# A change to a kernel

A Trainium2 kernel in raw Bass for eight cores. Each change is traced through the code before it is run; then its result is given, and at the end why.

## The inputs

From the reference program:

~~~python
D_MODEL = 1024
BATCH = 1
SEQ = 1024
DEPTH = 1
DEC_BATCH = 1
DEC_SEQ = 64
PAST_LEN = 1024
CHUNK = 64
HEAD_DIM = 64
N_HEADS = (D_MODEL // 2) // HEAD_DIM
ATT_DIM = N_HEADS * HEAD_DIM
CONV_DIM = D_MODEL // 2
CONV_W = 3
MIX_DIM = ATT_DIM + CONV_DIM
IN_DIM = 4 * ATT_DIM + N_HEADS + 4 * CONV_DIM
SPLIT_POINTS = (ATT_DIM, 2 * ATT_DIM, 3 * ATT_DIM, 4 * ATT_DIM, 4 * ATT_DIM + N_HEADS,
                4 * ATT_DIM + N_HEADS + CONV_DIM, 4 * ATT_DIM + N_HEADS + 2 * CONV_DIM,
                4 * ATT_DIM + N_HEADS + 3 * CONV_DIM)
Q_BLOCK = 128
ATTN_SCALE = HEAD_DIM ** -0.5
EPS = 1e-6
NEG = -1e30
kernel_name = "fox_shortconv_parallel_hybrid_step"
_drawn_inputs = setup_inputs
def setup_inputs(seed: int = 0) -> dict:
    key = jax.random.key(seed)
    ks = jax.random.split(key, 16)
    f32 = jnp.float32
    x_prompt = jax.random.normal(ks[0], (BATCH, SEQ, D_MODEL), f32)
    x_sample = jax.random.normal(ks[1], (DEC_BATCH, DEC_SEQ, D_MODEL), f32)
    cache_k = jax.random.normal(ks[2], (DEPTH, DEC_BATCH, PAST_LEN, N_HEADS, HEAD_DIM), f32)
    cache_v = jax.random.normal(ks[3], (DEPTH, DEC_BATCH, PAST_LEN, N_HEADS, HEAD_DIM), f32)
    cache_logf = jax.nn.log_sigmoid(3.0 + jax.random.normal(ks[4], (DEPTH, DEC_BATCH, PAST_LEN, N_HEADS), f32))
    state_conv = 0.5 * jax.random.normal(ks[5], (DEPTH, DEC_BATCH, CONV_W - 1, CONV_DIM), f32)
    norm_g = 1.0 + 0.01 * jax.random.normal(ks[6], (DEPTH, D_MODEL), f32)
    w_in = jax.random.normal(ks[7], (DEPTH, D_MODEL, IN_DIM), f32) * D_MODEL ** -0.5
    b_f = jax.random.uniform(ks[8], (DEPTH, N_HEADS), f32, minval=1.0, maxval=6.0)
    q_norm_g = 1.0 + 0.01 * jax.random.normal(ks[9], (DEPTH, HEAD_DIM), f32)
    k_norm_g = 1.0 + 0.01 * jax.random.normal(ks[10], (DEPTH, HEAD_DIM), f32)
    conv_w = jax.random.normal(ks[11], (DEPTH, CONV_W, CONV_DIM), f32) * CONV_W ** -0.5
    att_out_g = 1.0 + 0.01 * jax.random.normal(ks[12], (DEPTH, ATT_DIM), f32)
    conv_out_g = 1.0 + 0.01 * jax.random.normal(ks[13], (DEPTH, CONV_DIM), f32)
    w_out = jax.random.normal(ks[14], (DEPTH, MIX_DIM, D_MODEL), f32) * (0.5 * MIX_DIM ** -0.5)
    return {"x_prompt": x_prompt, "x_sample": x_sample, "cache_k": cache_k, "cache_v": cache_v,
            "cache_logf": cache_logf, "state_conv": state_conv, "norm_g": norm_g, "w_in": w_in,
            "b_f": b_f, "q_norm_g": q_norm_g, "k_norm_g": k_norm_g, "conv_w": conv_w,
            "att_out_g": att_out_g, "conv_out_g": conv_out_g, "w_out": w_out}
def setup_inputs(seed=0):
    import zlib
    import numpy as np
    out = dict(_drawn_inputs(seed))
    spreads = {}
    factors = {'cache_logf': 27.115,
     'state_conv': 9.285,
     'norm_g': 3.817,
     'q_norm_g': 8.0,
     'k_norm_g': 5.107,
     'att_out_g': 64.0,
     'conv_out_g': 64.0}
    for name, (base, spread) in spreads.items():
        noise = np.random.default_rng([zlib.crc32(name.encode()), seed]).standard_normal(out[name].shape)
        drawn = base * np.exp(spread * noise) if base else spread * noise
        out[name] = __import__('jax').numpy.asarray(drawn.astype(out[name].dtype))
    for name, factor in factors.items():
        out[name] = (out[name] * factor).astype(out[name].dtype)
    return out
~~~

## The kernel

This version passes the check below. Parts that the changes do not touch are left out, as marked.

~~~python
from contextlib import ExitStack
import concourse.bass as bass
from concourse import mybir
ALU = mybir.AluOpType
ACT = mybir.ActivationFunctionType
AX = mybir.AxisListType.X
F32 = mybir.dt.float32
F32R = mybir.dt.float32r
BF16 = mybir.dt.bfloat16
NCORES = 8
P = 128
DM = 1024
KD = DM // P
NH = 8
HD = 64
AD = NH * HD
CD = 512
CJ = CD // P
SEQ = 1024
NS = 64
QS = 10
PAST = 1024
PB = SEQ // P
OWN = PB - 1
NT = PB
NEW = PB
NB = 2 * PB + 1
EPS = 1e-6
HALO = 2
YC = P + QS
UC = P + HALO + QS
OC = HALO + UC
S0 = P
KVF = 2 * AD + NH
# ... lines 35 to 37 left out
V_C = AD - V_B
NOWN = 24
KINDS = [("q", j) for j in range(CJ)] + [(k, j) for j in range(CJ) for k in "ChB"] + [("g", j) for j in range(CJ)] + [
# ... lines 41 to 44 left out
for _name, _n in (("gx", KD), ("gq", 1), ("gk", 1), ("gk_row", HD), ("ga_g", CJ), ("gc_g", CJ), ("tap", CJ * 3), ("past", CJ * 2),
                  ("b_bc", NH), ("vis", NB), ("bias", NB)):
    SMALL[_name] = (sum(n for _, n in SMALL.values()), _n)
NSMALL = sum(n for _, n in SMALL.values())
TILES = list(range(PB))
XK = 2
W_FIRST = CHUNKS[0][1]
HALVES = [(slice(0, HD), slice(HD, P)), (slice(HD, P), slice(0, HD))]
WARM = 12
QUAD = 32
# ... lines 55 to 58 left out
def build(nc, x_tiles, x_rows, x_own, w_kvf, w_blocks, small, squares, masks, cached_kt, cached_v,
          cached_lf, y_t, k_own, v_own, lf_own, k_new, v_new, lf_new, last_u):
    ctx = ExitStack()
    with ctx:
        LIMIT = 229368
        def region(first, end=LIMIT):
            spot = [first]
            def put(name, shape, dt):
                size = 2 if dt == BF16 else 4
                for n in shape[1:]:
                    size *= n
                t = nc.alloc_sbuf_tensor_at(name, shape, dt, offset=spot[0])
                spot[0] += (size + 31) // 32 * 32
                assert spot[0] <= end, (name, spot[0], end)
                return t
            return put, spot
        put, spot = region(16512)
# ... lines 76 to 82 left out
        sel_s = put("sel_s", [P, P], F32R)
# ... lines 84 to 110 left out
        own_at = spot[0]
        scratch = put("scratch", [P, KD * OC], F32)
        own_sq = scratch[:, :].rearrange("p (k n) -> p k n", k=KD)
        q_f = scratch[:, 0:CJ * YC].rearrange("p (j n) -> p j n", j=CJ)
        q_sq = scratch[:, CJ * YC:2 * CJ * YC].rearrange("p (j n) -> p j n", j=CJ)
        gates, _ = region(own_at, spot[0])
        gc = gates("gc", [P, CJ, YC], F32)
        ga = gates("ga", [P, CJ, YC], F32)
        z_at = spot[0]
        z = put("z", [P, CJ, YC], F32)
        masks_f = region(z_at, spot[0])[0]("masks_f", [P, MASKS], F32)
        z_inv = put("z_inv", [P, YC], F32)
        conv_at = spot[0]
        z_sq = put("z_sq", [P, CJ, YC], F32)
        conv, _ = region(conv_at, spot[0])
# ... lines 126 to 128 left out
        a_sq = region(conv_at, spot[0])[0]("a_sq", [P, CJ, YC], F32)
        qp_hi = put("qp_hi", [P, NH, P], F32R)
        qp_lo = put("qp_lo", [P, NH, P], F32R)
        qs = put("qs", [P, CJ, QUAD], F32)
        kt = put("kt", [P, NH, SEQ], F32R)
        kt_new = put("kt_new", [P, CJ, NS], F32)
        v_at = spot[0]
        v_sb = put("v_sb", [P, NT, AD], F32)
        k_fresh = region(v_at + K_NEW_IN * AD * 4, v_at + PB * AD * 4)[0]("k_fresh", [NS, AD], F32)
        keys_at = spot[0]
        k_sq = put("k_sq", [P, AD], F32)
        kn = put("kn", [P, 2, AD], F32)
        keys_end = spot[0]
        w_raw = put("w_raw", [P, RAW, KVF], F32)
        ring_at = spot[0]
        ring = put("ring", [P, SLOTS - RAW, KD * P], F32)
        early, _ = region(ring_at + KD * P * 4, spot[0])
        xr1 = early("xr1", [P, KD * P], F32)
        xo = early("xo", [P, KD, OC], F32)
        first = spot[0]
        put, spot = region(first)
        x_at = first + 2 * KD * KVF * 4
        w_hi = put("w_hi", [P, KD, KVF], F32R)
        w_lo = put("w_lo", [P, KD, KVF], F32R)
        xh = put("xh", [P, 2, KD * 2 * P], F32R)
        xr0 = put("xr0", [P, KD * P], F32)
        xt = put("xt", [P, DM], F32)
# ... lines 156 to 162 stand in the diff
        before = put("before", [P, NB, NH], F32)
        neg_c = put("neg_c", [P, NB, NH], F32)
        neg_c2 = put("neg_c2", [P, NB, NH, 2], F32)
        p_s = put("p_s", [P, PAST + NS], F32)
        sums_end = spot[0]
        pt_s = put("pt_s", [P, PB + 1, P], F32)
        prob = put("prob", [P, 2, SEQ], F32)
        pt = put("pt", [P, 2, PB, 2, P], F32)
        assert spot[0] <= x_at + KD * 2 * P * 4
        o_s = put("o_s", [P, P], F32)
        att_t = put("att_t", [P, CJ, YC], F32)
        a_inv = put("a_inv", [P, YC], F32)
# ... lines 175 to 181 stand in the diff
        ps = ctx.enter_context(nc.psum_tensor("ps", [P, 8, 512], F32))
        sem = lambda name: ctx.enter_context(nc.semaphore(name))
        consts_loaded = sem("consts_loaded")
        small_loaded = sem("small_loaded")
        x_first_loaded = [sem("x_first_loaded_0"), sem("x_first_loaded_1")]
        x_loaded = [sem("x_loaded_0"), sem("x_loaded_1")]
        xt_loaded = sem("xt_loaded")
        xo_loaded = sem("xo_loaded")
        raw_loaded = [sem(f"raw_loaded_{i}") for i in range(RAW)]
        block_loaded = [sem(f"block_loaded_{i}") for i in range(SLOTS)]
        cache_k_loaded = [sem("cache_k_loaded_0"), sem("cache_k_loaded_1")]
# ... lines 193 to 198 stand in the diff
        u_stored = sem("u_stored")
        y_stored = sem("y_stored")
        consts_made = sem("consts_made")
        pads_made = sem("pads_made")
        dve_chain = sem("dve_chain")
        w_first_high = sem("w_first_high")
        w_first_low = sem("w_first_low")
        x_first_high = sem("x_first_high")
        x_first_low = sem("x_first_low")
        x_high_made = sem("x_high_made")
        x_low_made = sem("x_low_made")
        x_squared = sem("x_squared")
        x_rooted = sem("x_rooted")
        x_inverted = sem("x_inverted")
        w_high_made = sem("w_high_made")
# ... lines 214 to 222 left out
        kt_low_made = sem("kt_low_made")
# ... lines 224 to 233 left out
        q_squared = sem("q_squared")
        q_summed = sem("q_summed")
        q_rooted = sem("q_rooted")
        q_scaled = sem("q_scaled")
        q_high_made = sem("q_high_made")
        q_ready = sem("q_ready")
        u_kept = sem("u_kept")
        z_squared = sem("z_squared")
        z_summed = sem("z_summed")
        z_rooted = sem("z_rooted")
        z_normed = sem("z_normed")
        gates_made = sem("gates_made")
        z_gated = sem("z_gated")
        f_step = sem("f_step")
        lf_made = sem("lf_made")
# ... lines 249 to 254 stand in the diff
        c_taken_dve = sem("c_taken_dve")
        scored = sem("scored")
        max_made = sem("max_made")
        exp_made = sem("exp_made")
        p_scaled = sem("p_scaled")
        p_turned = sem("p_turned")
        p_taken_dve = sem("p_taken_dve")
        p_taken_act = sem("p_taken_act")
        sample_den_made = sem("sample_den_made")
        sample_p_taken = sem("sample_p_taken")
        sample_weighed = sem("sample_weighed")
        o_taken = sem("o_taken")
        o_turned = sem("o_turned")
        sample_put = sem("sample_put")
        weighed = sem("weighed")
# ... lines 270 to 295 left out
            return NOWN + OUT_ITEMS.index((branch, n // 2))
        def block_ready(b):
            return block_loaded[slot(b)], 16 * ((b + RAW) // SLOTS + (slot(b) >= RAW))
        def block_used(b):
            if b < NOWN:
                return block_made, b + 1
            branch, m = OUT_ITEMS[b - NOWN]
            return (out_z_made if branch == "z" else out_a_made), 2 * m + 2
        def own_cols(kind):
            return slice(0, OC) if kind in "Ch" else slice(HALO, HALO + YC)
        def score_bank(i):
            return 3 if i % 2 else 0
        Z_BANKS = [2, 2, 2, 2, 0, 1, 2, 3]
        A_BANKS = [0, 1, 2, 3, 4, 5, 0, 1]
        def x_view(p):
# ... lines 311 to 316 stand in the diff
            dve = C_GROUPS[g][3]
            return (c_taken_dve if dve else c_taken_act), sum(C_GROUPS[n][3] == dve for n in range(g + 1))
        program = ctx.enter_context(nc.Block())
        @program.sync
        def _(sp):
            def load_x(p):
                t = TILES[p]
                if p >= 2:
                    sp.wait_ge(x_low_made, p if p > 2 else 1)
                sp.dma_start(x_raw(p), x_tiles[t]).then_inc(x_loaded[p % 2], 16)
            def load_x_part(p, k0, k1, loaded):
                sp.dma_start(x_raw(p)[:, k0:k1, :], x_tiles[TILES[p]][:, k0:k1, :]).then_inc(loaded, 16)
            def load_xt(p):
                t = TILES[p]
                if p:
                    sp.wait_ge(x_squared, p)
                sp.dma_start(xt[:, :], x_rows[t * P:(t + 1) * P, :]).then_inc(xt_loaded, 16)
            def load_w(k):
                if k >= RAW:
                    sp.wait_ge(w_low_made, k - RAW + 1)
                sp.dma_start(w_raw[:, k % RAW, :], w_kvf[:, k, :]).then_inc(raw_loaded[k % RAW], 16)
            def load_block(b):
                i = slot(b)
                if b >= SLOTS:
                    sp.wait_ge(*block_used(b - SLOTS))
                elif i < RAW:
                    sp.wait_ge(w_low_made, KD)
                elif i == RAW + 1:
                    sp.wait_ge(x_low_made, 2)
# ... lines 346 to 351 stand in the diff
            load_x_part(1, 0, XK, x_first_loaded[1])
            load_w(1)
            load_x_part(0, XK, KD, x_loaded[0])
            load_w(2)
            load_x_part(1, XK, KD, x_loaded[1])
            load_w(3)
            sp.dma_start(xo[:, :, :], x_own).then_inc(xo_loaded, 16)
            load_w(4)
            sp.dma_start(squares_f[:, :], squares).then_inc(consts_loaded, 16)
            sp.dma_start(masks_f[:, :], masks).then_inc(consts_loaded, 16)
            load_w(5)
            load_xt(0)
            load_w(6)
            load_w(7)
            load_block(0)
# ... lines 367 to 380 left out
                if p == 3:
                    sp.wait_ge(k_gained, 1)
                    sp.dma_start(k_new, k_fresh[:, :]).then_inc(k_stored, 16)
                    sp.wait_ge(vf_taken, 1)
                    sp.dma_start(v_new, v_sb[0:NS, 0, :]).then_inc(v_stored, 16)
            for b in range(3 * LAST - 1, NOWN):
                load_block(b)
            sp.wait_ge(chunk_made, 3 * LAST)
            sp.wait_ge(x_low_made, NT)
            sp.wait_ge(x_squared, NT)
            for half in (1, 0):
                cols = slice(half * 512, (half + 1) * 512)
                sp.dma_start(ckt[:, :, cols], cached_kt[:, :, cols]).then_inc(cache_k_loaded[half], 16)
            for b in range(NOWN, NOWN + 2):
                load_block(b)
# ... lines 396 to 401 stand in the diff
            sp.dma_start(v_own, v_sb[:, OWN, :]).then_inc(v_stored, 16)
            load_block(NOWN + 3)
            sp.dma_start(y_out[:, :, :], x_own[:, :, HALO:HALO + YC]).then_inc(residual_loaded, 16)
            sp.wait_ge(u_kept, 2 * CJ)
            sp.dma_start(last_u, u_last[:, :, :]).then_inc(u_stored, 16)
# ... lines 407 to 412 stand in the diff
                sp.wait_ge(y_made, min(j + 2, NOUT - 1))
                if j + 2 == NOUT:
                    sp.wait_ge(y_last_made, 1)
                sp.dma_start(y_t[:, j:j + 2, :], y_out[:, j:j + 2, :]).then_inc(y_stored, 16)
            sp.wait_ge(k_stored, 32)
            sp.wait_ge(v_stored, 32)
            sp.wait_ge(lf_stored, 32)
            sp.wait_ge(u_stored, 16)
            sp.wait_ge(y_stored, 16 * NOUT // 2)
        @program.scalar
        def _(act):
            def x_high(p):
                act.wait_ge(x_loaded[p % 2], 16 * (p // 2 + 1))
                if p >= 2:
                    act.wait_ge(chunk_made, 3 * (p - 1))
# ... lines 428 to 452 left out
            def square_b(p):
# ... lines 454 to 456 left out
                act.activation(k_sq[:, K_A:AD], bank[:, 0:K_B], ACT.Square).then_inc(k_squared, 1)
# ... lines 458 to 461 left out
            def k_root(p):
# ... lines 463 to 465 left out
                act.activation(k_rms[:, t, :], k_ss[:, t, :], ACT.Sqrt, scale=1.0 / HD, bias=k_eps[:, t:t + 1]).then_inc(k_rooted, 1)
            def take_vf(p):
# ... lines 468 to 471 left out
                act.activation(v_sb[:, t, V_B:AD], bank[:, 0:V_C], ACT.Copy, scale=x_inv[:, t:t + 1])
                act.activation(fx[:, t, :], bank[:, V_C:V_C + NH], ACT.Copy, scale=x_inv[:, t:t + 1]).then_inc(vf_taken, 1)
            def kt_high(p):
# ... lines 475 to 479 left out
                for odd, (r, _) in enumerate(HALVES):
                    ins = act.copy(kt[r, odd:NH:2, t * P:(t + 1) * P], bank[r])
                ins.then_inc(kt_high_made, 1)
# ... lines 483 to 514 left out
            for p in range(2, LAST):
# ... lines 516 to 518 left out
                if p == 4:
                    act.wait_ge(q_summed, 2)
                    for n in range(2):
                        act.activation(q_sq[:, 2 * n:2 * n + 2, :], ps[:, 6 + n, 0:2 * YC].rearrange("p (j n) -> p j n", n=YC), ACT.Sqrt,
                                       scale=1.0 / HD, bias=eps_c[:, :]).then_inc(q_rooted, 1)
# ... lines 524 to 534 left out
                if p == 3:
                    act.wait_ge(block_taken, CJ)
                    act.activation(q_sq, q_f, ACT.Square).then_inc(q_squared, 1)
                if p == 5:
                    act.wait_ge(q_scaled, 1)
                    for odd, (r, other) in enumerate(HALVES):
                        for to in (r, other):
                            ins = act.copy(qp_hi[to, odd:NH:2, :], q_f[r, :, 0:P])
                    ins.then_inc(q_high_made, 1)
# ... lines 544 to 559 left out
            def take_c(g):
                s0, s1, bank, dve = C_GROUPS[g]
                if not dve:
                    act.wait_ge(c_turned, g + 1)
                    act.wait_ge(c_cleared, 1)
                    act.copy(neg_ct[0:2 * NH, s0 * P:s1 * P], ps[0:2 * NH, bank, 0:(s1 - s0) * P]).then_inc(c_taken_act, 1)
            def soft_sample():
                act.wait_ge(max_made, 1)
                act.activation(p_s[:, :], ps[:, S_BANK:S_BANK + 3, :].rearrange("p b n -> p (b n)")[:, 0:PAST + NS], ACT.Exp,
# ... lines 569 to 576 left out
            def p_second(i):
# ... lines 578 to 580 left out
                act.copy(pt[:, i // 2 % 2, CJ:PB, i % 2, :], ps[:, 6, :].rearrange("p (b n) -> p b n", n=P)).then_inc(p_taken_act, 1)
# ... lines 582 to 593 left out
            act.copy(pt_s[0:NS, NEW, :], ps[0:NS, 6, 0:P]).then_inc(p_taken_act, 1)
# ... lines 595 to 605 left out
                if i in (5, 7):
                    att_high(i // 2 - 2)
            p_second(NH - 1)
            att_high(2)
            act.activation(warm[:, :], eps_c[:, :], ACT.Sqrt)
            att_high(3)
            act.wait_ge(a_summed, 1)
            act.activation(a_inv[:, :], ps[:, 6, 0:YC], ACT.Sqrt, scale=1.0 / AD, bias=eps_c[:, :]).then_inc(a_rooted, 1)
        @program.gpsimd
        def _(pool):
            pool.memset(ones_f[:, :], 1.0).then_inc(pads_made, 1)
            pool.memset(qs[:, :, :], 0.0).then_inc(pads_made, 1)
            pool.memset(lf[:, NEW, :], 0.0).then_inc(pads_made, 1)
            pool.memset(head_ones[:, :], 0.0).then_inc(pads_made, 1)
            pool.memset(qp_lo[:, :, :].bitcast(F32), 0.0).then_inc(pads_made, 1)
# ... lines 621 to 627 stand in the diff
                    pool.wait_ge(own_folded, n)
                pool.tensor_tensor(own_sq[:, 0:half, :], own_sq[:, 0:half, :], own_sq[:, half:2 * half, :], ALU.add).then_inc(own_folded, 1)
            def fold(squares, folded, ready):
                for j in range(1, CJ):
                    pool.wait_ge(ready, j + 1)
                    if j > 1:
                        pool.wait_ge(folded, j - 1)
                    pool.tensor_tensor(squares[:, 0, :], squares[:, 0, :], squares[:, j, :], ALU.add).then_inc(folded, 1)
            fold(z_sq, z_folded, z_squared)
            pool.wait_ge(chunk_made, 3 * NT)
            pool.memset(neg_ct[:, :].bitcast(F32), 0.0).then_inc(c_cleared, 1)
            fold(a_sq, a_folded, a_squared)
            for n in range(NOUT - 1):
                pool.wait_ge(out_z_put, n + 1)
                pool.wait_ge(y_normed, n + 1)
                pool.tensor_tensor(y_out[:, n, :], y_out[:, n, :], y_sum[:, n % 3, :], ALU.add).then_inc(y_made, 1)
        @program.vector
        def _(dve):
            done = [0]
            def link(ins):
                done[0] += 1
                ins.then_inc(dve_chain, 1)
                dve.wait_ge(dve_chain, done[0])
            def x_low(p):
                dve.wait_ge(x_high_made, p + 1)
                v = x_view(p)
                ks = slice(XK if p < 2 else 0, KD)
                dve.tensor_tensor(v[:, ks, 1, :], x_raw(p)[:, ks, :], v[:, ks, 0, :].bitcast(F32), ALU.subtract).then_inc(x_low_made, 1)
            def x_first(p):
                dve.wait_ge(x_first_high, p + 1)
                v = x_view(p)
                dve.tensor_tensor(v[:, 0:XK, 1, :], x_raw(p)[:, 0:XK, :], v[:, 0:XK, 0, :].bitcast(F32), ALU.subtract).then_inc(x_first_low, 1)
            def w_lower(k, c0=0, c1=KVF):
                high, low, n = (w_high_made, w_low_made, k + 1) if c1 == KVF else (w_first_high, w_first_low, 1)
                dve.wait_ge(high, n)
                dve.scalar_tensor_tensor(out=w_lo[:, k, c0:c1], in0=w_raw[:, k % RAW, c0:c1], scalar=gx[:, k:k + 1],
                                         in1=w_hi[:, k, c0:c1].bitcast(F32), op0=ALU.mult, op1=ALU.subtract).then_inc(low, 1)
# ... lines 665 to 673 left out
            def k_norm(p):
                t = TILES[p]
                heads = lambda a: a.rearrange("p (h d) -> p h d", d=HD)
# ... lines 677 to 680 left out
                na = K_A // HD
                for c, (h0, h1) in enumerate(((0, na), (na, NH))):
                    src = ps[:, chunk_bank(p, c), 0:(h1 - h0) * HD]
                    dve.tensor_tensor(heads(kn[:, p % 2, h0 * HD:h1 * HD]), heads(src),
                                      k_inv[:, t, h0:h1].unsqueeze(2).to_broadcast([P, h1 - h0, HD]), ALU.mult).then_inc(k_taken, 1)
                if t in (0, OWN):
# ... lines 687 to 689 left out
                    dve.tensor_tensor(heads(out[:, :]), heads(kn[0:r, p % 2, :]),
                                      gk_row[0:r, :].unsqueeze(1).to_broadcast([r, NH, HD]), ALU.mult).then_inc(k_gained, 1)
            def kt_low(p):
# ... lines 693 to 695 left out
                cols = slice(t * P, (t + 1) * P)
                for odd, (r, other) in enumerate(HALVES):
                    ins = dve.tensor_tensor(kt[other, odd:NH:2, cols], bank[r], kt[r, odd:NH:2, cols].bitcast(F32), ALU.subtract)
                ins.then_inc(kt_low_made, 1)
            def take_block(b):
                kind, j = KINDS[b]
                cols = own_cols(kind)
                got = ps[:, own_bank(b), 0:cols.stop - cols.start]
                dve.wait_ge(block_made, b + 1)
                if kind in "qag":
                    to = {"q": q_f, "a": ga, "g": gc}[kind]
# ... lines 707 to 710 left out
                if kind == "h":
                    for to, c0, n in ((0, 0, HALO + P), (HALO + P, HALO + YC, HALO), (UC - QS + HALO, HALO + P, QS)):
                        ins = dve.tensor_tensor(u_sb[:, to:to + n], got[:, c0:c0 + n], c_sb[:, c0:c0 + n], ALU.mult)
                    ins.then_inc(block_taken, 1)
                    dve.wait_ge(block_taken, b + 1)
                    s = slice(HALO + P, HALO + P + HALO)
# ... lines 717 to 723 left out
                if kind == "B":
                    dve.tensor_tensor(z[:, j, 0:P], got[:, 0:P], y_cv[:, 0:P], ALU.mult)
                    dve.tensor_tensor(z[:, j, S0:YC], got[:, S0:YC], y_cv[:, UC - QS:UC], ALU.mult).then_inc(block_taken, 1)
                    dve.wait_ge(block_taken, b + 1)
            def own_norm(k0, k1):
                for k in range(k0, k1):
                    ins = dve.scalar_tensor_tensor(out=ho[:, k, :], in0=xo[:, k, :], scalar=gx[:, k:k + 1], in1=r_own[:, :],
                                                   op0=ALU.mult, op1=ALU.mult)
                if k1 == KD:
                    ins.then_inc(own_normed, 1)
            def q_norm():
                dve.wait_ge(pads_made, 3)
                dve.wait_ge(q_rooted, 2)
                link(dve.reciprocal(q_sq, q_sq))
                link(dve.tensor_tensor(q_f, q_f, q_sq, ALU.mult))
                for j in range(CJ):
                    for half in range(2):
                        r = slice(half * HD, (half + 1) * HD)
                        ins = dve.tensor_scalar(qs[r, j, half * QS:(half + 1) * QS], q_f[r, j, S0:YC], gq_new[r, :], None, ALU.mult)
                ins.then_inc(q_ready, 1)
                dve.tensor_scalar(q_f[:, :, 0:P], q_f[:, :, 0:P], gq_prompt[:, :], None, ALU.mult).then_inc(q_scaled, 1)
# ... lines 745 to 755 left out
            link(dve.tensor_scalar(gq_new[:, :], gq[:, :], HD ** -0.5, None, ALU.mult))
# ... lines 757 to 771 left out
            dve.tensor_copy(sel_s[:, :], masks_f[:, P + NS:MASKS]).then_inc(consts_made, 1)
# ... lines 773 to 775 left out
            k_sum(1)
            k_norm(1)
            take_block(0)
            take_block(1)
            tok(2)
            for p in range(2, LAST):
                b = OWN_AT[p][0]
                if p == 2:
                    kt_low(0)
                    take_block(b)
                    x_low(3)
                    k_sum(p)
                    take_block(b + 1)
                    kt_low(1)
                else:
# ... lines 791 to 797 stand in the diff
                        ins.then_inc(q_ready, 1)
                    take_block(b)
                    kt_low(p - 1)
                    k_sum(p)
                    take_block(b + 1)
                k_norm(p)
                tok(p + 1)
                if p == 4:
                    q_norm()
                take_block(b + 2)
            dve.wait_ge(vf_taken, NT)
            link(dve.tensor_tensor(fx[:, :, :], fx[:, :, :], b_bc[:, :].unsqueeze(1).to_broadcast([P, NT, NH]), ALU.add))
            link(dve.tensor_scalar(f2[:, :, :], fx[:, :, :], -1.0, None, ALU.mult))
            dve.tensor_tensor(f1[:, :, :], fx[:, :, :], f2[:, :, :], ALU.min).then_inc(f_step, 1)
            take_block(17)
            kt_low(LAST - 1)
            dve.wait_ge(z_rooted, 1)
            link(dve.reciprocal(z_inv[:, :], z_inv[:, :]))
            dve.tensor_tensor(z[:, :, :], z[:, :, :], z_inv[:, :].unsqueeze(1).to_broadcast([P, CJ, YC]), ALU.mult).then_inc(z_normed, 1)
# ... lines 817 to 821 left out
            link(dve.tensor_tensor(f4[:, :, :], f2[:, :, :], f4[:, :, :], ALU.subtract))
            link(dve.tensor_tensor(f4[:, :, :], f4[:, :, :], f1[:, :, :], ALU.mult))
            link(dve.tensor_tensor(f3[:, :, :], f3[:, :, :], f4[:, :, :], ALU.add))
            dve.wait_ge(pads_made, 3)
            dve.scalar_tensor_tensor(out=lf[:, 0:PB, :], in0=fx[:, 0:PB, :], scalar=0.0, in1=f3[:, 0:PB, :], op0=ALU.min, op1=ALU.subtract)
            dve.scalar_tensor_tensor(out=lf[0:NS, NEW, :], in0=fx[0:NS, 0, :], scalar=0.0, in1=f3[0:NS, 0, :], op0=ALU.min,
                                     op1=ALU.subtract).then_inc(lf_made, 1)
# ... lines 829 to 831 left out
            dve.wait_ge(sums_made, 2)
            n = NB * NH
            link(dve.tensor_tensor(total[:, :, :], ps[:, 7, n:2 * n].rearrange("p (b h) -> p b h", h=NH),
                                   vis[:, :].unsqueeze(2).to_broadcast([P, NB, NH]), ALU.mult))
            link(dve.memset(before[:, 0:NEW + 2:NEW + 1, :], 0.0))
            for b in range(1, PB):
                link(dve.tensor_tensor(before[:, b:b + NEW + 2:NEW + 1, :], before[:, b - 1:b + NEW + 1:NEW + 1, :],
                                       total[:, b - 1:b + NEW + 1:NEW + 1, :], ALU.add))
            take_block(20)
            link(dve.tensor_tensor(before[:, NEW, :], before[:, NB - 1, :], total[:, NB - 1, :], ALU.add))
            link(dve.tensor_tensor(before[:, :, :], before[:, :, :], bias[:, :].unsqueeze(2).to_broadcast([P, NB, NH]), ALU.subtract))
            link(dve.scalar_tensor_tensor(out=neg_c[:, :, :], in0=ps[:, 7, 0:n].rearrange("p (b h) -> p b h", h=NH), scalar=-1.0,
                                          in1=before[:, :, :], op0=ALU.mult, op1=ALU.subtract))
            link(dve.tensor_copy(neg_c2[:, :, :, 0].bitcast(F32R), neg_c[:, :, :]))
            dve.tensor_tensor(neg_c2[:, :, :, 1], neg_c[:, :, :], neg_c2[:, :, :, 0], ALU.subtract).then_inc(neg_c_made, 1)
# ... lines 847 to 854 stand in the diff
            def take_c(g):
                s0, s1, bank, by_dve = C_GROUPS[g]
                if by_dve:
                    dve.wait_ge(c_turned, g + 1)
                    dve.wait_ge(c_cleared, 1)
                    dve.tensor_copy(neg_ct[0:2 * NH, s0 * P:s1 * P], ps[0:2 * NH, bank, 0:(s1 - s0) * P]).then_inc(c_taken_dve, 1)
            def top_sample():
                dve.wait_ge(scored, 1)
                dve.tensor_reduce(neg_max[:, NH:NH + 1], ps[:, S_BANK:S_BANK + 3, :].rearrange("p b n -> p (b n)")[:, 0:PAST + NS], AX,
                                  ALU.max, negate=True).then_inc(max_made, 1)
            def top(i):
                dve.wait_ge(scored, i + 2)
                s = score_bank(i)
                dve.tensor_reduce(neg_max[:, i:i + 1], ps[:, s:s + 2, :].rearrange("p b n -> p (b n)"), AX,
                                  ALU.max, negate=True).then_inc(max_made, 1)
# ... lines 870 to 895 left out
            for half, bank in enumerate((2, 7)):
                dve.tensor_copy(pt_s[:, CJ * half:CJ * half + CJ, :], ps[:, bank, :].rearrange("p (b n) -> p b n", n=P)).then_inc(
# ... lines 898 to 901 left out
            for i in range(2, NH):
                scale_p(i - 1)
                top(i)
                if i == 3:
                    dve.wait_ge(o_turned, 1)
                    for half in range(2):
                        r = slice(half * HD, (half + 1) * HD)
                        src = ps[r, 2, P:2 * P].rearrange("p (j n) -> p j n", n=QUAD)
                        ins = dve.tensor_copy(att_t[r, :, S0:YC], src[:, :, half * QS:(half + 1) * QS])
                    ins.then_inc(sample_put, 1)
                    dve.wait_ge(gates_made, 2)
                    dve.wait_ge(z_normed, 1)
                    for j in range(CJ):
                        ins = dve.scalar_tensor_tensor(out=z[:, j, :], in0=z[:, j, :], scalar=gc_g[:, j:j + 1], in1=gc[:, j, :],
                                                       op0=ALU.mult, op1=ALU.mult)
                    ins.then_inc(z_gated, 1)
# ... lines 918 to 946 left out
        def _(pe):
            def product(out, a_hi, a_lo, b_hi_, b_lo_, first, last):
                pe.matmul(out, a_hi, b_hi_, start=first, stop=False)
                pe.matmul(out, a_hi, b_lo_, start=False, stop=False)
                return pe.matmul(out, a_lo, b_hi_, start=False, stop=last)
            def chunk(p, c, k):
                c0, c1 = CHUNKS[c]
                x = x_view(p)
                w = slice(c0, c1)
# ... lines 956 to 966 left out
            def turn_k(p):
# ... lines 968 to 970 left out
                else:
                    pe.wait_ge(kt_low_made, p)
# ... lines 973 to 976 left out
            def own_block(b):
                w = block(b).rearrange("p (k n) -> p k n", k=KD)
                cols = own_cols(KINDS[b][0])
                out = ps[:, own_bank(b), 0:cols.stop - cols.start]
                pe.wait_ge(*block_ready(b))
                for k in range(KD):
                    m = pe.matmul(out, w[:, k, :], ho[:, k, cols], start=k == 0, stop=k == KD - 1)
# ... lines 984 to 992 left out
            pe.wait_ge(pads_made, 1)
# ... lines 994 to 1005 left out
                    for c in range(3):
                        if k == 0 and p == 0 and c == 1:
                            pe.wait_ge(w_low_made, 1)
                        m = chunk(p, c, k)
                        if k == KD - 1:
                            m.then_inc(chunk_made, 1)
                if k == 3:
                    pe.wait_ge(own_folded, 3)
                    pe.matmul(ps[:, 6, 0:OC], ones_f[:, :], own_sq[:, 0, :], start=True, stop=True).then_inc(own_summed, 1)
            own(0)
            own(1)
            for p in range(2, LAST):
                b = OWN_AT[p][0]
                pe.wait_ge(x_low_made, p + 1)
                chunk_whole(p, 0)
# ... lines 1021 to 1027 stand in the diff
                turn_k(0 if p == 2 else p - 1)
                chunk_whole(p, 1)
                own(b + 1)
                if p == 2:
                    turn_k(1)
                chunk_whole(p, 2)
                own(b + 2)
            pe.wait_ge(x_low_made, NT)
            chunk_whole(LAST, 2)
            own(17)
            turn_k(LAST - 1)
            pe.wait_ge(z_folded, CJ - 1)
            pe.matmul(ps[:, 7, 0:YC], ones_f[:, :], z_sq[:, 0, :], start=True, stop=True).then_inc(z_summed, 1)
            chunk_whole(LAST, 0)
            own(18)
# ... lines 1043 to 1053 left out
            own(22)
            own(23)
            def turn_c(g):
                s0, s1, bank, _ = C_GROUPS[g]
                for s in range(s0, s1):
                    m = pe.transpose(ps[0:2 * NH, bank, (s - s0) * P:(s - s0 + 1) * P],
                                     neg_c2[:, s, :, :].rearrange("p h n -> p (h n)"), ident)
                m.then_inc(c_turned, 1)
            pe.wait_ge(neg_c_made, 1)
            pe.wait_ge(q_ready, 1)
            pe.wait_ge(vf_taken, NT)
            pe.wait_ge(k_taken, 2 * NT)
            for g in range(3):
                turn_c(g)
            pe.wait_ge(kt_low_made, PB)
# ... lines 1069 to 1076 stand in the diff
            def score_sample():
                for g in (0, 1, 2):
                    pe.wait_ge(*c_taken(g))
                for half in range(2):
                    c0 = (NEW + 1) * P + half * 512
                    pe.matmul(ps[:, S_BANK + half, :], sel_s[:, :], neg_ct[:, c0:c0 + 512], start=False, stop=True, skip_group_check=True)
                out = ps[:, S_BANK + 2, 0:NS]
                for j in range(CJ):
                    pe.matmul(ps[j * QUAD:(j + 1) * QUAD, S_BANK + 2, 0:NS], qs[:, j, :], kt_new[:, j, :], start=True, stop=True)
                pe.matmul(out, sel_s[:, :], neg_ct[:, NEW * P:NEW * P + NS], start=False, stop=False, skip_group_check=True)
                pe.matmul(out, ident_b[:, :], mask_s_b[:, :], start=False, stop=True, skip_group_check=True).then_inc(scored, 1)
            def score(i):
                if i == 0:
                    pe.wait_ge(sel_made, 1)
                    pe.wait_ge(q_ready, 2)
                    pe.wait_ge(kt_low_made, PB)
                    pe.wait_ge(*c_taken(3))
                    pe.wait_ge(*c_taken(4))
                elif i == 1:
# ... lines 1096 to 1107 stand in the diff
                pe.wait_ge(p_scaled, i + 1)
                for g in range(2):
                    if g:
                        pe.wait_ge(p_taken_act, i + 1)
                    elif i:
                        pe.wait_ge(p_taken_dve, i)
                    for n in range(CJ):
                        b = CJ * g + n
                        m = pe.transpose(ps[:, 5 + g, n * P:(n + 1) * P], prob[:, i % 2, b * P:(b + 1) * P], ident)
                    m.then_inc(p_turned, 1)
            def turn_sample():
                pe.wait_ge(exp_made, 1)
                for b in range(PB):
                    m = pe.transpose(ps[:, 2 if b < CJ else 7, b % CJ * P:(b % CJ + 1) * P], p_s[:, b * P:(b + 1) * P], ident)
                m.then_inc(p_turned, 1)
                pe.transpose(ps[0:NS, 6, 0:P], p_s[:, PAST:PAST + NS], ident).then_inc(p_turned, 1)
            def weigh_sample(part):
                pe.wait_ge(sample_p_taken, part + 1)
                if part == 0:
                    pe.wait_ge(cache_v_loaded, 16)
# ... lines 1128 to 1134 stand in the diff
                        rows_j = slice(j * QUAD, (j + 1) * QUAD)
                        m = pe.matmul(ps[rows_j, 2, 0:P], pt_s[0:NS, NEW, rows_j], v_sb[0:NS, 0, j * P:(j + 1) * P], start=False, stop=True)
                    m.then_inc(sample_weighed, 1)
            def weigh(p, part):
                if part == 0:
                    pe.wait_ge(p_taken_dve, 2 * p + 2)
                    if p >= 2:
                        pe.wait_ge(att_put, p - 1)
                else:
                    pe.wait_ge(p_taken_act, 2 * p + 3)
                cols = slice(p % 2 * P, (p % 2 + 1) * P)
                for b in range(CJ * part, CJ * part + CJ):
                    for n, (r, _) in enumerate(HALVES):
                        m = pe.matmul(ps[r, 7, cols], v_sb[:, b, p * P + n * HD:p * P + (n + 1) * HD], pt[:, p % 2, b, n, :],
                                      start=b == 0, stop=b == PB - 1)
# ... lines 1150 to 1224 left out
_OUTS = [("y_t", (P, NOUT, YC)), ("k_own", (P, AD)), ("v_own", (P, AD)), ("lf_own", (P, NH)), ("k_new", (NS, AD)),
         ("v_new", (NS, AD)), ("lf_new", (NS, NH)), ("last_u", (P, CJ, 4))]
def kernel(**inputs):
# ... lines 1228 to 1232 left out
    f0 = 4 * AD
    col = {"q": 0, "a": 3 * AD, "B": f0 + NH, "C": f0 + NH + CD, "h": f0 + NH + 2 * CD, "g": f0 + NH + 3 * CD}
# ... lines 1235 to 1240 left out
    for branch, m in OUT_ITEMS:
        rows = slice(CJ, KD) if branch == "z" else slice(0, CJ)
        blocks.append(np.concatenate([outs[2 * m][:, rows], outs[2 * m + 1][:, rows]], axis=1))
    q, z32 = np.arange(P), np.float32(0)
    hidden = np.float32(-1e30)
    shared = {
        "w_kvf": by_row_block(np.concatenate([w[:, AD:3 * AD], w[:, f0:f0 + NH]], axis=1)),
        "w_blocks": np.stack(blocks).reshape(NOWN + NOUT, P, KD * P),
        "cached_kt": a["cache_k"][0, 0].reshape(PAST, CJ, P).transpose(2, 1, 0),
        "cached_v": a["cache_v"][0, 0].reshape(PB, P, AD).transpose(1, 0, 2),
        "cached_lf": a["cache_logf"][0, 0].reshape(PB, P, NH).transpose(1, 0, 2),
        "squares": np.concatenate([np.eye(P, dtype=np.float32), (q[:, None] <= q[None, :]).astype(np.float32)], axis=1),
    }
    gains = {
        "gx": a["norm_g"][0].reshape(KD, P).T, "gq": np.tile(a["q_norm_g"][0], 2)[:, None], "gk": np.tile(a["k_norm_g"][0], 2)[:, None],
        "gk_row": np.broadcast_to(a["k_norm_g"], (P, HD)), "ga_g": by_channel(a["att_out_g"])[:, :, 0],
# ... lines 1257 to 1261 left out
    row_used = row % QUAD < 2 * QS
    row_head = row // QUAD * 2 + row % QUAD // QS
# ... lines 1264 to 1268 left out
    for c in range(NCORES):
        tile_0 = x[0:P] if c == last_core else fresh
        order = [b for b in range(PB - 1) if b != c][c == last_core:] + [c]
        tiles = [tile_0] + [x[b * P:(b + 1) * P] for b in order]
        q0 = min(c * QS, NS - QS)
        own_x = np.zeros((OC, DM), np.float32)
        own_x[HALO:HALO + P] = x[c * P:(c + 1) * P]
        own_x[HALO + P:HALO + YC] = xs[q0:q0 + QS]
# ... lines 1277 to 1282 left out
        seen = np.array([c == last_core] + [b <= c for b in order] + [True] * (NB - PB))
# ... lines 1284 to 1288 left out
        after = np.arange(NS)[None, :] > q0 + row[:, None] % QUAD % QS
# ... lines 1290 to 1303 left out
    heads = lambda m: m.reshape(1, 1, -1, NH, HD)
    y_new = np.concatenate([m[S0:] for m in y[0:last_core - 1]] + [y[last_core - 1][S0 + (last_core * QS - NS):]])
    return (np.concatenate([m[0:P] for m in y])[None], y_new[None],
            heads(np.concatenate(get("k_own"))), heads(np.concatenate(get("v_own"))),
            np.concatenate(get("lf_own")).reshape(1, 1, SEQ, NH), last[0:2].reshape(1, 1, 2, CD),
            heads(get("k_new")[0]), heads(get("v_new")[0]), get("lf_new")[0].reshape(1, 1, NS, NH), last[2:4].reshape(1, 1, 2, CD))
~~~

## The check

Each version is built for the chip and then run in the instruction-level simulator with its race detector on. The run must end, and the outputs must be finite and agree with the reference within bounds. A version can fail by a data race, a semaphore race, a deadlock, NaN or inf, wrong values, a read of memory that it has not written, or a refusal by the build. The simulator fills memory that was never written with NaN and refuses most reads of bytes that still belong to an earlier tile.

## Change 1, to the kernel above

~~~diff
--- before.py
+++ after.py
@@ -156,7 +156,7 @@
         k_out = k_sq
         put, spot = region(first)
         cv = put("cv", [P, PB, AD], F32)
-        sel = put("sel", [P, NH, P], F32R)
+        sel = put("sel", [P, 2, P], F32R)
         neg_ct = put("neg_ct", [P, NB * P], F32R)
         sums_at = spot[0]
         total = put("total", [P, NB, NH], F32)
@@ -175,7 +175,10 @@
         att_g = put("att_g", [P, CJ, YC], F32)
         assert spot[0] <= x_at + KD * 2 * P * 4
         put, spot = region(x_at + KD * 2 * P * 4)
+        ckt_at = spot[0]
         ckt = put("ckt", [P, CJ, PAST], F32)
+        kd_a = region(ckt_at, spot[0])[0]("kd_a", [P, 4, SEQ], F32R)
+        kd_b = region(first, first + PB * AD * 4)[0]("kd_b", [P, 2, SEQ], F32R)
         y_out = put("y_out", [P, NOUT, YC], F32)
         put, _ = region(sums_at, sums_end)
         y_sum = put("y_sum", [P, 3, YC], F32)
@@ -193,6 +196,7 @@
         cache_v_loaded = sem("cache_v_loaded")
         cache_lf_loaded = sem("cache_lf_loaded")
         residual_loaded = sem("residual_loaded")
+        kd_loaded = [sem(f"kd_loaded_{i}") for i in range(1, NH // 2)]
         k_stored = sem("k_stored")
         v_stored = sem("v_stored")
         lf_stored = sem("lf_stored")
@@ -249,6 +253,8 @@
         sums_made = sem("sums_made")
         neg_c_made = sem("neg_c_made")
         sel_made = sem("sel_made")
+        cache_scored = sem("cache_scored")
+        cache_weighed = sem("cache_weighed")
         c_turned = sem("c_turned")
         c_cleared = sem("c_cleared")
         c_taken_act = sem("c_taken_act")
@@ -311,6 +317,8 @@
             return xh[:, 1 - p % 2, :].rearrange("p (k s n) -> p k s n", s=2, n=P)
         def x_raw(p):
             return (xr1 if p == 1 else xr0)[:, :].rearrange("p (k n) -> p k n", n=P)
+        def kd(i):
+            return kd_a[:, i - 2, :] if i < 6 else kd_b[:, i - 6, :]
         C_GROUPS = [(8, 12, 0, False), (12, 16, 1, True), (16, 17, 2, False), (0, 4, 0, True), (4, 8, 1, True)]
         S_BANK = 5
         def c_taken(g):
@@ -346,6 +354,11 @@
                 elif i > RAW + 1:
                     sp.wait_ge(own_normed, 1)
                 sp.dma_start(block(b), w_blocks[b]).then_inc(block_loaded[i], 16)
+            def load_kd(p):
+                for odd, (r, other) in enumerate(HALVES):
+                    i = 2 * p + odd
+                    sp.dma_start(kd(i)[r, :].bitcast(F32), kt[r, i, :].bitcast(F32)).then_inc(kd_loaded[p - 1], 16)
+                    sp.dma_start(kd(i)[other.start:other.start + 2, :].bitcast(F32), neg_ct[2 * i:2 * i + 2, 0:SEQ].bitcast(F32)).then_inc(kd_loaded[p - 1], 16)
             sp.dma_start(small_f[:, :], small).then_inc(small_loaded, 16)
             load_w(0)
             load_x_part(0, 0, XK, x_first_loaded[0])
@@ -396,6 +409,12 @@
             sp.wait_ge(chunk_made, 3 * NT)
             sp.dma_start(cv[:, :, :], cached_v).then_inc(cache_v_loaded, 16)
             load_block(NOWN + 2)
+            sp.wait_ge(cache_scored, 2)
+            sp.wait_ge(kt_low_made, PB)
+            sp.wait_ge(*c_taken(3))
+            sp.wait_ge(*c_taken(4))
+            load_kd(1)
+            load_kd(2)
             sp.wait_ge(k_gained, 2)
             sp.dma_start(k_own, k_out[:, :]).then_inc(k_stored, 16)
             sp.wait_ge(vf_taken, NT)
@@ -407,6 +426,8 @@
             sp.wait_ge(lf_made, 1)
             sp.dma_start(lf_own, lf[:, OWN, :]).then_inc(lf_stored, 16)
             sp.dma_start(lf_new, lf[0:NS, NEW, :]).then_inc(lf_stored, 16)
+            sp.wait_ge(cache_weighed, 2)
+            load_kd(3)
             for b in range(NOWN + 4, NOWN + NOUT):
                 load_block(b)
             for j in range(0, NOUT, 2):
@@ -621,7 +642,10 @@
             pool.wait_ge(pads_made, 5)
             pool.memset(head_ones[0:HD, 0:HD], 1.0).then_inc(pads_made, 1)
             pool.memset(head_ones[HD:P, HD:P], 1.0).then_inc(pads_made, 1)
-            pool.wait_ge(pads_made, 7)
+            for odd, (_, other) in enumerate(HALVES):
+                rows = slice(other.start, other.start + 2)
+                pool.memset(qp_lo[rows, 2 + odd:NH:2, :].bitcast(F32), 1.0).then_inc(pads_made, 1)
+            pool.wait_ge(pads_made, 9)
             pool.wait_ge(own_squared, 1)
             for n, half in enumerate((CJ, 2, 1)):
                 if n:
@@ -791,7 +815,7 @@
                     x_low(p + 1)
                     if p == 6:
                         dve.wait_ge(q_high_made, 1)
-                        dve.wait_ge(pads_made, 7)
+                        dve.wait_ge(pads_made, 9)
                         for odd, (r, _) in enumerate(HALVES):
                             ins = dve.tensor_tensor(qp_lo[r, odd:NH:2, :], q_f[r, :, 0:P], qp_hi[r, odd:NH:2, :].bitcast(F32),
                                                     ALU.subtract)
@@ -847,8 +871,8 @@
             take_block(21)
             kt_low(LAST)
             for half in range(2):
-                first_of = sel_s[:, half * QS:P:QUAD].bitcast(F32)
-                ins = dve.tensor_copy(sel[:, half:NH:2, :], first_of.unsqueeze(2).to_broadcast([P, CJ, P]))
+                first_of = sel_s[:, half * QS:half * QS + 1].bitcast(F32)
+                ins = dve.tensor_copy(sel[:, half, :], first_of.to_broadcast([P, P]))
             ins.then_inc(sel_made, 1)
             take_block(22)
             take_block(23)
@@ -1021,7 +1045,7 @@
                 own(b)
                 if p == 4:
                     pe.wait_ge(q_squared, 1)
-                    pe.wait_ge(pads_made, 7)
+                    pe.wait_ge(pads_made, 9)
                     for n in range(2):
                         pe.matmul(ps[:, 6 + n, 0:2 * YC], head_ones[:, :], q_sq[:, 2 * n:2 * n + 2, :].rearrange("p j n -> p (j n)"),
                                   start=True, stop=True).then_inc(q_summed, 1)
@@ -1069,8 +1093,9 @@
             for half in (1, 0):
                 pe.wait_ge(cache_k_loaded[half], 16)
                 for j in range(CJ):
-                    pe.matmul(ps[j * QUAD:(j + 1) * QUAD, S_BANK + half, :], qs[:, j, :], ckt[:, j, half * 512:(half + 1) * 512],
-                              start=True, stop=True)
+                    m = pe.matmul(ps[j * QUAD:(j + 1) * QUAD, S_BANK + half, :], qs[:, j, :], ckt[:, j, half * 512:(half + 1) * 512],
+                                  start=True, stop=True)
+                m.then_inc(cache_scored, 1)
             for g in (3, 4):
                 pe.wait_ge(*c_taken(g - 3))
                 turn_c(g)
@@ -1096,12 +1121,16 @@
                     pe.wait_ge(block_taken, NOWN)
                 else:
                     pe.wait_ge(exp_made, i)
+                    pe.wait_ge(kd_loaded[i // 2 - 1], 64)
                 for half in range(2):
                     out = ps[:, score_bank(i) + half, :]
                     cols = slice(half * 512, (half + 1) * 512)
                     pe.matmul(out, qp_hi[:, i, :], kt[:, i, cols], start=True, stop=False)
-                    pe.matmul(out, qp_lo[:, i, :], kt[:, i, cols], start=False, stop=False)
-                    m = pe.matmul(out, sel[:, i, :], neg_ct[:, cols], start=False, stop=half == 0)
+                    if i < 2:
+                        pe.matmul(out, qp_lo[:, i, :], kt[:, i, cols], start=False, stop=False)
+                        pe.matmul(out, sel[:, i, :], neg_ct[:, cols], start=False, stop=half == 0)
+                    else:
+                        pe.matmul(out, qp_lo[:, i, :], kd(i)[:, cols], start=False, stop=half == 0)
                 m = pe.matmul(out[:, 512 - P:512], ident_b[:, :], future_b[:, :], start=False, stop=True)
                 m.then_inc(scored, 1)
             def turn_p(i):
@@ -1128,7 +1157,8 @@
                 for b in range(CJ * part, CJ * part + CJ):
                     for j in range(CJ):
                         rows_j = slice(j * QUAD, (j + 1) * QUAD)
-                        pe.matmul(ps[rows_j, 2, 0:P], pt_s[:, b, rows_j], cv[:, b, j * P:(j + 1) * P], start=b == 0, stop=False)
+                        m = pe.matmul(ps[rows_j, 2, 0:P], pt_s[:, b, rows_j], cv[:, b, j * P:(j + 1) * P], start=b == 0, stop=False)
+                m.then_inc(cache_weighed, 1)
                 if part:
                     pe.wait_ge(p_taken_act, 1)
                     for j in range(CJ):
~~~

### Trace

1. The hunks, in order.
- `sel` shrinks from `[P, NH, P]` to `[P, 2, P]`, so later tensors of that region move down 3072 bytes.
- `kd_a` overlays `ckt`; `kd_b` overlays the first half of `cv`.
- New semaphores: `kd_loaded` (3), `cache_scored`, `cache_weighed`. `kd(i)` maps heads 2..5 to `kd_a` and 6..7 to `kd_b`.
- SP: `load_kd(p)` copies `kt` and `neg_ct` rows into `kd`; pairs 1, 2 come after four new waits, pair 3 after `cache_weighed` 2.
- Pool: two more memsets put 1.0 in two rows of `qp_lo`; `pads_made` waits go from 7 to 9 (Pool, DVE, PE).
- DVE: `sel` is filled for two heads only.
- PE: increments after the cache score and cache weighing; heads 2..7 drop the `sel` matmul and stream `kd(i)` against `qp_lo`.

2. Layout. `KVF` is 2·512+8 = 1032, so `w_hi` and `w_lo` take 33024 bytes each and `x_at = first + 66048`. `cv` takes 16384, `sel` now 1024, `neg_ct` 17·128·4 = 8704. `total` starts at 26112 (was 29184), and `sums_end` is 33184 (was 36256). `pt_s` 4608, `prob` 8192 and `pt` 16384 end at 62368. Does anything meet a new live neighbour? The moved tensors lie over `w_hi`, `w_lo` or odd tiles' `xh` half, all read by chunk matmuls up to the last tile. Early writers such as `total` are over `w_hi` both before and after. `att_t`, formerly across `x_at`, is written far later. `y_sum` is anchored at `sums_at`, so it keeps its overlap with `total` and what follows. Closed.

3. Sizes of the overlays. `kd_a` is 4·1024·4 = 16384, equal to `ckt`; `region(ckt_at, spot[0])` is evaluated before `y_out` is put, so its end matches exactly. `kd_b` is 8192 inside the 16384 of `cv`. Both fit.

4. The algebra. For even i, `r` is partitions 0–63 and `other` 64–127. The old second matmul had q_lo on `r` and zeros on `other`; the third added rows 2i, 2i+1 of `neg_ct` through `sel`. Now `kd(i)[r]` is `kt[r, i]`, the high part, and `kd(i)[other.start:other.start + 2]` is `neg_ct[2 * i:2 * i + 2, 0:SEQ]`. Head 2: copies rows 4, 5 to partitions 64, 65. Head 5: rows 10, 11 to 0, 1. Head 7: rows 14, 15 to 0, 1. `turn_c` flattens `neg_c2[:, s, h, n]` as 2h+n, so these are the right high and low rows.

5. The ones. `qp_lo[rows, 2 + odd:NH:2, :]`: odd 0 gives partitions 64–65 for heads 2, 4, 6; odd 1 gives 0–1 for 3, 5, 7. That agrees with step 4. The zero memset is ordered ahead by `pool.wait_ge(pads_made, 5)`. DVE later writes only `qp_lo[r, odd:NH:2, :]`, the other half, so the ones survive. Heads 0 and 1 keep zeros there and still use `kt`, whose `other` half is the low part.

6. `pads_made`: 5 + 2 + 2 = 9, so each wait of 9 means every memset. PE's wait of 9 covers `head_ones`, and DVE's wait covers the ones; PE receives them through `q_ready` 2 in `score(0)`. No further trip depends on exactly 7 in the printed lines. Closed.

7. `sel`: `sel_s[:, 0:1]` and `sel_s[:, 10:11]`. By `row_head = row // QUAD * 2 + row % QUAD // QS` columns 0 and 10 belong to heads 0 and 1. `sel[:, i, :]` is read only for i < 2. Right and in bounds.

8. Are all bytes that `kd(i)[:, cols]` reads written? Only 66 of 128 partitions are written by `load_kd`; 62 rows keep old content. For `kd_a` that is `ckt`, filled on all partitions by `cached_kt`; for `kd_b` it is `cv`, filled by `cached_v`. Both are finite draws and meet zeros of `qp_lo`, so they add 0. Could the read be refused as another tile's data? These are fixed-address tensors with no slot or release, and the bytes were written. PE itself waited `cache_k_loaded` and `cache_v_loaded` before. The old rows are unrounded float32 read as float32r; the Trainium skill does not say that this is refused. A residual risk, without a line that makes it fail.

9. Overwrite of `ckt`. SP waits `cache_scored` 2. The loop `for half in (1, 0)` increments on the last matmul of each half, j = 3. The Trainium skill's tensor engine page states that matmuls start and complete in program order, so 2 means all eight reads are over. `ckt` has no other printed reader.

10. Sources of the copies. `kt[r]` is written by ScalarE, then read by `kt_low`, which increments `kt_low_made`; the wait for `PB` covers all eight tiles. `neg_ct` columns 0:1024 are groups 3 and 4, `(0, 4, ...)` and `(4, 8, ...)`; SP waits `c_taken(3)` = DVE 2 and `c_taken(4)` = DVE 3. No later printed write to either.

11. DMA form. Both sides are bitcast to F32, so no cast is asked of SP; the Trainium skill's DMA page allows casts only from GpSimd. Partitions are in dim 0, runs are 4096 bytes. Each pair issues 4 copies ·16 = 64 on its own semaphore, and PE waits the full 64: `kd_loaded[0]` for heads 2, 3, `[1]` for 4, 5, `[2]` for 6, 7. An intermediate count proves nothing, but 64 is the total.

12. Deadlock on the first group? SP now stops before `k_own`, block 27, the residual and later blocks. The cache scores and `c_taken` need own blocks, `ckt`, and the decay sums; the loads of blocks through 26, `ckt` and `cv` are issued earlier. The cached log-forget load is in left-out lines, not in the moved tail. Out blocks matter only after `z_gated`, at i = 3 of the DVE loop. `score(0)` and `score(1)` do not wait for `kd`. Closed.

13. Deadlock on pair 3? `score(6)` waits for `kd_loaded[2]`, which needs both calls of `weigh_sample`. Their place in PE's loop is left out. But `score(6)` already waits `exp_made` 6, the sample and heads 0..4. Head 4's exponent needs `top(4)`, which follows DVE's `dve.wait_ge(o_turned, 1)` at i = 3. That needs the finished sample weighing. So both parts precede `score(6)`. SP's earlier waits (`u_kept`, `lf_made`, `k_gained`) are met by own-block and chunk work. Closed.

14. Overwrite of `cv`. `m.then_inc(cache_weighed, 1)` stands after the b loop in each part, on the last `cv` matmul of that part; 2 covers b = 0..7. `kd_b` is written only then. The bank 2 group's flags are untouched.

15. Flags in `score`: for i ≥ 2 the start matmul is followed by one with `stop=half == 0`; half 1 ends with the mask matmul. The sums have the same terms as before, with ones exact. No finding.

16. Nothing found fails. The riskiest new access is the matmul over the 62 stale rows of `kd(i)`, closed by the full loads of `ckt` and `cv` and the zeros in `qp_lo`; next is the reuse of `cv`, closed by `sp.wait_ge(cache_weighed, 2)`. The forecast is a pass, with some doubt about the float32r check and left-out lines.

Verdict before the run: it passes the check (chance of passing: 80 in 100).

### Result

The version read memory that it had not written, or went out of bounds.

~~~text
RuntimeError: Attempt to read data for sbuf tensor kd_a_125 (id: 82) accessed memory that's potentially conflicting with
  - ckt_124 (line 70, 
~~~

## Trying a fix

The message is cut, but it names the read tensor, `kd_a`, and the bytes' conflicting owner, `ckt`. Step 8 counted the unwritten rows but wrongly dismissed the refusal. For each head `load_kd` writes 64 partitions from `kt` and 2 from `neg_ct`; `kd(i)[:, cols]` in `score` reads 128. The other 62 were last written through `ckt`, and zeros in `qp_lo` do not stop the read. `kd_b` has the same slip over `cv`. The repair must write those 62 rows through `kd` with finite values before the read. Copying the low part from `kt[other]`, already covered by SP's wait for `kt_low_made`, keeps the DMA destinations disjoint. Narrowing the matmul would not serve odd heads, whose rows are 0 to 1 and 64 to 127.

~~~diff
--- before.py
+++ after.py
@@ -359,4 +359,6 @@
                     i = 2 * p + odd
                     sp.dma_start(kd(i)[r, :].bitcast(F32), kt[r, i, :].bitcast(F32)).then_inc(kd_loaded[p - 1], 16)
+                    rest = slice(other.start + 2, other.stop)
+                    sp.dma_start(kd(i)[rest, :].bitcast(F32), kt[rest, i, :].bitcast(F32)).then_inc(kd_loaded[p - 1], 16)
                     sp.dma_start(kd(i)[other.start:other.start + 2, :].bitcast(F32), neg_ct[2 * i:2 * i + 2, 0:SEQ].bitcast(F32)).then_inc(kd_loaded[p - 1], 16)
             sp.dma_start(small_f[:, :], small).then_inc(small_loaded, 16)
@@ -1122,5 +1124,5 @@
                 else:
                     pe.wait_ge(exp_made, i)
-                    pe.wait_ge(kd_loaded[i // 2 - 1], 64)
+                    pe.wait_ge(kd_loaded[i // 2 - 1], 96)
                 for half in range(2):
                     out = ps[:, score_bank(i) + half, :]
~~~

Every head of `kd_a` and `kd_b` now has 64 + 2 + 62 = 128 partitions written through its own tensor. Each pair issues six copies, so its semaphore reaches 96, the new wait. The added rows hold finite low parts and meet zeros in `qp_lo`, so the scores keep their value. The same SP waits guard sources and overlays. The remaining risk is a second fault in left-out lines, such as the order around the sample weighing. Chance of passing: 86 in 100.

The patched version passed the check.

The pass confirms that writing all 128 partitions through `kd`, with a wait for 96, ends the refusal; it does not test the `kd_b` part alone, and the patched version was not run on a chip. It keeps the change, for one more copy per head, but it only quiets the check: the added rows meet the same zeros of `qp_lo` as the stale rows did, so the scores are the same with and without them. The cause's "must write those 62 rows" is too strong: a matmul split over the 64 and 2 written rows would not read them.

## Why change 1 failed

The deciding rule is printed with the check: most reads of bytes that still belong to an earlier tile are refused, and fixed addresses are no exception. Before the change heads 2 to 7 streamed `kt`, whose high half ScalarE writes and whose other half `kt_low` writes, all under the one name.

By the code only the checker objects: the stale rows are finite loaded inputs and meet zeros of `qp_lo`, so they add nothing. A chip was not run.

The trace in hindsight. Step 8 went wrong. It asked whether the read could be refused as another tile's data, and answered "These are fixed-address tensors with no slot or release, and the bytes were written". That assumed ownership follows slots, and that a write under the old name counts for a read under the new one. Step 8 had already set `kd(i)[:, cols]` beside the two destinations of `load_kd` and counted the gap of 62 rows; asking under which name those rows were last written would have shown the fault.

The remark that PE had waited for `cache_k_loaded` shows that the bytes are finite, not whose they are. Step 16 repeats the error by calling the stale rows "closed by the full loads of `ckt` and `cv`". The zero products of step 8 are right arithmetic and bear only on the value. Of the steps that the repair rests on, 4, 5 and 10 hold: the patched version keeps their rows of decay and ones, and its added copy reads low parts that the wait for `kt_low_made` in step 10 already covers.

To carry over. When a new tensor is laid over an older one at a fixed address, compare the partitions written under the new name with those the matmul reads; zero weights against the leftover rows do not satisfy the simulator's ownership check.
